# A change to a kernel

A Trainium2 kernel in raw Bass. Each change is traced through the code before it is run; then its result is given, and at the end why.

## The inputs

From the reference program:

~~~python
D_MODEL = 1024
BATCH = 1
SEQ = 512
DEPTH = 2
CHUNK = 64
N_MIXERS = 2
N_A_LAYERS = (DEPTH + 1) // 2
N_B_LAYERS = DEPTH // 2
RMS_EPS = 1e-6
A_HEADS = 16
A_HEAD_DIM = D_MODEL // A_HEADS
A_KV_RANK = D_MODEL // 4
A_IDX_HEADS = 8
A_IDX_DIM = 64
A_TOPK_MAX = 256
A_QBLOCK = 128
A_SPLITS = [A_HEADS * A_HEAD_DIM,
            A_HEADS * A_HEAD_DIM + A_KV_RANK,
            A_HEADS * A_HEAD_DIM + A_KV_RANK + A_IDX_HEADS * A_IDX_DIM,
            A_HEADS * A_HEAD_DIM + A_KV_RANK + A_IDX_HEADS * A_IDX_DIM + A_IDX_DIM]
A_IN_COLS = A_SPLITS[-1] + A_IDX_HEADS
B_K_HEADS = 8
B_V_HEADS = 16
B_HEAD_DIM = 128
B_CONV = 4
B_KEY_WIDTH = B_K_HEADS * B_HEAD_DIM
B_VAL_WIDTH = B_V_HEADS * B_HEAD_DIM
B_CONV_WIDTH = 2 * B_KEY_WIDTH + B_VAL_WIDTH
B_IN_COLS = B_CONV_WIDTH + B_VAL_WIDTH + 2 * B_V_HEADS
P_HEADS = 8
P_N_KEYS = 128
P_N_EXPERTS = P_N_KEYS * P_N_KEYS
P_QUERY_DIM = 256
P_HALF = P_QUERY_DIM // 2
P_TOPK = 16
P_TOKEN_BLOCK = 128
def setup_inputs(seed: int = 0) -> dict:
    key = jax.random.key(seed)
    ks = jax.random.split(key, 20)
    nrm = jax.random.normal
    D = D_MODEL
    dt = jnp.exp(jax.random.uniform(ks[10], (N_B_LAYERS, B_V_HEADS),
                                    minval=float(np.log(1e-3)), maxval=float(np.log(0.1))))
    return {
        "x": nrm(ks[0], (BATCH, SEQ, D), jnp.float32),
        "c": nrm(ks[1], (BATCH, D), jnp.float32),
        "a_w_in": nrm(ks[2], (N_A_LAYERS, D, A_IN_COLS)) * D ** -0.5,
        "a_kv_norm": 1.0 + 0.02 * nrm(ks[3], (N_A_LAYERS, A_KV_RANK)),
        "a_w_uk": nrm(ks[4], (N_A_LAYERS, A_KV_RANK, A_HEADS, A_HEAD_DIM)) * A_KV_RANK ** -0.5,
        "a_w_uv": nrm(ks[5], (N_A_LAYERS, A_KV_RANK, A_HEADS, A_HEAD_DIM)) * A_KV_RANK ** -0.5,
        "a_w_out": nrm(ks[6], (N_A_LAYERS, A_HEADS * A_HEAD_DIM, D)) * (A_HEADS * A_HEAD_DIM) ** -0.5,
        "b_w_in": nrm(ks[7], (N_B_LAYERS, D, B_IN_COLS)) * D ** -0.5,
        "b_conv": nrm(ks[8], (N_B_LAYERS, B_CONV, 1, B_CONV_WIDTH)) * B_CONV ** -0.5,
        "b_a_log": jnp.log(jax.random.uniform(ks[9], (N_B_LAYERS, B_V_HEADS), minval=1.0, maxval=16.0)),
        "b_dt_bias": dt + jnp.log(-jnp.expm1(-dt)),
        "b_out_norm": 1.0 + 0.02 * nrm(ks[11], (N_B_LAYERS, B_HEAD_DIM)),
        "b_w_out": nrm(ks[12], (N_B_LAYERS, B_VAL_WIDTH, D)) * B_VAL_WIDTH ** -0.5,
        "p_w_q": nrm(ks[13], (DEPTH, D, P_HEADS * P_QUERY_DIM)) * D ** -0.5,
        "p_sub_keys": nrm(ks[14], (DEPTH, P_HEADS, 2, P_N_KEYS, P_HALF)) * P_HALF ** -0.5,
        "p_u": nrm(ks[15], (DEPTH, P_N_EXPERTS, D)) * D ** -0.5,
        "p_v": nrm(ks[16], (DEPTH, P_N_EXPERTS, D)),
        "ada_w": nrm(ks[17], (DEPTH, D, 6 * D)) * (0.5 * D ** -0.5),
        "ada_b": 0.02 * nrm(ks[18], (DEPTH, 6 * D)),
        "final_norm": 1.0 + 0.02 * nrm(ks[19], (D,)),
    }
def setup_inputs(seed=0):
    import zlib
    import numpy as np
    out = dict(_drawn_inputs(seed))
    spreads = {}
    factors = {'a_kv_norm': 3.215, 'b_out_norm': 4.607, 'final_norm': 2.833}
    for name, (base, spread) in spreads.items():
        noise = np.random.default_rng([zlib.crc32(name.encode()), seed]).standard_normal(out[name].shape)
        drawn = base * np.exp(spread * noise) if base else spread * noise
        out[name] = __import__('jax').numpy.asarray(drawn.astype(out[name].dtype))
    for name, factor in factors.items():
        out[name] = (out[name] * factor).astype(out[name].dtype)
    return out
~~~

## The kernel

This version passes the check below. Parts that the changes do not touch are left out, as marked.

~~~python
import math
from contextlib import ExitStack, contextmanager
import concourse.bass as bass
from concourse import mybir
from concourse.alu_op_type import AluOpType as ALU
F32 = mybir.dt.float32
F32R = mybir.dt.float32r
BF16 = mybir.dt.bfloat16
U32 = mybir.dt.uint32
I32 = mybir.dt.int32
ACT = mybir.ActivationFunctionType
AX = mybir.AxisListType
ds = bass.ds
P = 128
T = 512
TT = T // P
D = 1024
KD = D // P
EPS = 1e-6
CHUNK = 64
HEADS, HD, RANK = 16, 64, 256
IH, ID = 8, 64
# ... lines 23 to 44 left out
KH, VH, BD = 8, 16, 128
# ... lines 46 to 62 left out
RING = 4
U_AHEAD = NK - U_LAST - 4 * (TD // 32)
ROWS_EARLY, ROWS_STEP = 32, 8
# ... lines 66 to 99 left out
        for i, per in self.loops:
# ... lines 101 to 103 left out
    def turn(self, key, by=1):
        v = self.now(key)
        self.n[key] = self.n.get(key, 0) + by
        return v
# ... lines 108 to 118 left out
def hybrid_trunk(nc, x_t, c_t, ada_w, ada_b, a_w_in, a_kv_norm, a_w_uk, a_w_uv, a_w_out, b_w_in, b_conv,
# ... lines 120 to 122 left out
    def sem(name):
        if name not in sems:
            sems[name] = ctx.enter_context(nc.semaphore(name))
        return sems[name]
    def sb(name, shape, dt=F32, where=None):
        return (where or ctx).enter_context(nc.sbuf_tensor(name, shape, dt))
    def dram(name, shape, dt=F32):
        return nc.dram_tensor(name, shape, dt).ap()
    with ctx:
        bank = [ctx.enter_context(nc.psum_tensor(f"bank{b}", [P, T], F32)) for b in range(8)]
        psum_full = [sem(f"psum_full{b}") for b in range(8)]
        psum_free = [sem(f"psum_free{b}") for b in range(8)]
# ... lines 135 to 140 left out
        ones = sb("ones", [P, P])
        eps = sb("eps", [P, 1])
# ... lines 143 to 147 left out
        part = ExitStack()
# ... lines 149 to 194 left out
        part = ExitStack()
# ... lines 196 to 213 left out
        I = sb("I", [P, TT, PM, TOPK], where=stage_)
# ... lines 215 to 249 left out
        part = ExitStack()
        stage_ = ExitStack()
        gs = sb("gs", [P, 2, 2, KD, P], F32R, where=stage_)
        stage_.close()
        us = sb("us", [P, 2, 4, TT, P], where=part)
        tri = sb("tri", [P, P], where=part)
# ... lines 256 to 261 stand in the diff
        stage_.close()
# ... lines 263 to 269 stand in the diff
        alog = sb("alog", [P, VH], where=solve_)
        dtb = sb("dtb", [P, VH], where=solve_)
        convw = sb("convw", [P, 2 * KH + VH, 4], where=solve_)
# ... lines 273 to 279 stand in the diff
        ktok = sb("ktok", [P, TT, P], where=solve_)
        pack = sb("pack", [P, 2, 5, T], where=solve_)
        amat = sb("amat", [P, 2, TT, P], where=solve_)
        solve_.close()
        solve_ = ExitStack()
        SA = sb("SA", [P, 2, HB, HB], where=solve_)
        X = sb("X", [P, 2, HB, HB], where=solve_)
        solve_.close()
        solve_ = ExitStack()
# ... lines 289 to 308 left out
        S = sb("S", [P, 2, 4, P], where=solve_)
        on = sb("on", [P, 2, 4, P], where=solve_)
        ssq = sb("ssq", [P, 2, 4], where=solve_)
        gw0 = sb("gw0", [P, 2, KD, P], F32R, where=solve_)
        solve_.close()
        solve_ = ExitStack()
# ... lines 315 to 326 left out
        a_dram = dram("a_scratch", [VH, TT, P, P])
        t_dram = dram("t_scratch", [2, 2 * VH * TT, 2, HB, HB])
# ... lines 329 to 342 left out
        pack_dram = dram("pack_scratch", [VH, P, 5, T])
# ... lines 344 to 370 left out
        marks = {}
        @block.tensor
        def _(pe):
# ... lines 374 to 376 left out
            def take(b):
                pe.wait_ge(psum_free[b], t.turn(b))
# ... lines 379 to 654 left out
            def peer(l):
# ... lines 656 to 721 left out
                for s in range(4):
                    pe.wait_ge(psum_full[s], t.now(s))
                    pe.sem_inc(sem(f"down_used{s}"), 1)
# ... lines 725 to 755 left out
            def deltanet():
                mark("gdn")
                mark("gdn_heads")
                for b in (2, 3, 7, 7):
                    marks["gdn_heads"][b] += 1
# ... lines 761 to 778 left out
                narrow_columns(7, sq[:, 0, :], 2 * VH)
                head_tile(1)
                pe.wait_ge(sem("gdn_from_dve"), 2)
                pe.wait_ge(sem("gdn_masks"), 3)
                g_all = graw.rearrange("p t h -> p (t h)")
                n = TT * VH
                take(2)
                nc.tensor.matmul(bank[2][:, 0:n], tri[:, :], g_all, start=True, stop=True)
                nc.tensor.matmul(bank[2][:, n:2 * n], ones[:, :], g_all, start=True, stop=True).then_inc(psum_full[2], 1)
                take(3)
                for tt in range(TT):
                    for r in (0, NARROW):
                        mm = nc.tensor.matmul(bank[3][r:r + VH, tt * P:(tt + 1) * P], graw[:, tt, :], tri[:, :],
                                              start=True, stop=True)
# ... lines 793 to 801 stand in the diff
                    take(2 + a)
                    n = 2 * i + a
                    nc.tensor.matmul(bank[2 + a][:, :], pick[:, n:n + 1].to_broadcast([P, P]), sums_[:, :],
# ... lines 805 to 811 stand in the diff
                            c = slice(tt * P, (tt + 1) * P)
                            mm = nc.tensor.matmul(bank[b][:, c], c_[:, 1, c], c_[:, rhs, c], start=True, stop=True)
                        mm.then_inc(psum_full[b], 1)
                def turn(b, i, tile):
                    take(b)
                    for tt in range(TT):
                        mm = nc.tensor.transpose(bank[b][:, tt * P:(tt + 1) * P], cy[:, i % 2, tile, tt * P:(tt + 1) * P],
                                                 ident[:, :])
                    mm.then_inc(psum_full[b], 1)
# ... lines 821 to 839 left out
                for g in range(SPLIT_GATES, VH):
# ... lines 841 to 846 left out
                def solve(m, s, h):
# ... lines 848 to 855 left out
                    for tt in range(TT):
                        c, q = slice(tt * P, (tt + 1) * P), slice(tt * CHUNK, (tt + 1) * CHUNK)
# ... lines 858 to 892 left out
                for n in range(STEPS):
                    g, tt, b = n // TT, n % TT, 2 + n % 2
                    c = slice(tt * P, (tt + 1) * P)
# ... lines 896 to 960 left out
        def _(sp):
            t = Tally(sp)
            for name, turn in FREE_AT_START.items():
                sp.sem_inc(sem(name), turn)
# ... lines 965 to 1042 left out
            def peer(l):
# ... lines 1044 to 1049 left out
                def load_keys(s, i):
                    n, h = t.turn(f"keys{s % 2}"), s % 2
                    sp.wait_ge(psum_full[4 + h], n + marks[f"router{l}"].get(4 + h, 0) - l * PM // 2)
# ... lines 1053 to 1064 left out
                for s in range(4):
                    if s == 2:
                        sp.wait_ge(sem("hx_ready"), KD * (2 * l + 2))
                        for h in range(2):
                            sp.wait_ge(psum_full[6 + h], marks[f"router{l}"].get(6 + h, 0) + 1)
# ... lines 1070 to 1080 left out
                per = {f"{name}{s}": 1 for name in ("raw", "gelu") for s in range(4)}
# ... lines 1082 to 1090 left out
                def block(par, n, first, last_block=True):
                    if last_block:
                        sp.wait_ge(sem("gst_ready"), t.turn("gst") + 1)
                        sp.sem_inc(sem("seen"), 1)
# ... lines 1095 to 1137 left out
                per = {f"{name}{s}": 2 for name in ("raw", "act") for s in range(4)} | {"gg0": 1, "gg1": 1}
# ... lines 1139 to 1144 left out
            def deltanet():
# ... lines 1146 to 1161 left out
                sp.dma_start(w_beta[:, :, :], tile_of(b_w_in, C_BETA, 2 * VH)).then_inc(sem("gdn_params"), 16)
# ... lines 1163 to 1168 left out
                def load_gate(g):
# ... lines 1170 to 1173 left out
                    sp.dma_start(gate_slot(g), tile_of(b_w_in, (2 * KH + VH + g) * P)).then_inc(gate_loaded(g)[0], 16)
# ... lines 1175 to 1182 left out
                    sp.wait_ge(sem("pack_ready"), 4 * n + 5)
# ... lines 1184 to 1204 left out
                        sp.dma_start(SA[u * CHUNK:(u + 1) * CHUNK, q, :, :], a_v[:, c, c]).then_inc(sem("SA_loaded"), 16)
# ... lines 1206 to 1306 left out
        def _(pool):
            nc.gpsimd.memset(cond[:, :, :], 0.0).then_inc(sem("cond_zero"), 1)
            nc.gpsimd.memset(eps[:, :], EPS).then_inc(sem("cond_zero"), 1)
            nc.gpsimd.memset(ones[:, :], 1.0).then_inc(sem("consts"), 1)
# ... lines 1311 to 1329 left out
            def ada_sums(n):
# ... lines 1331 to 1333 left out
                for step, width in enumerate((4, 2, 1)):
                    to = part[:, 0:width, :] if width > 1 else ada_sum(n).unsqueeze(1)
                    if step > 0:
                        pool.wait_ge(sem("ada_summed"), ada_summed(n - 1) + step)
                    nc.gpsimd.tensor_tensor(to, part[:, 0:width, :], part[:, width:2 * width, :], ALU.add
# ... lines 1339 to 1350 left out
            def step(ins):
                ins.then_inc(sem("pool_step"), 1)
                pool.wait_ge(sem("pool_step"), t.turn("pool_step") + 1)
# ... lines 1354 to 1398 left out
            def deltanet():
# ... lines 1400 to 1415 left out
                pool.sem_inc(sem("gdn_masks"), 3)
                head_low(2)
                pool.wait_ge(sem("gdn_masks"), 3)
                pool.wait_ge(sem("gdn_from_dve"), 4)
                wide = [P, TT, P]
                def column(of, n):
# ... lines 1422 to 1430 stand in the diff
                        pool.wait_ge(sem(f"pack_stored{a}"), 16 * i + 16)
                        for f, by in ((1, bege), (2, ekd)):
                            nc.gpsimd.tensor_tensor(pack[:, a, f, :].rearrange("p (t c) -> p t c", c=P), ktok[:, :, :],
                                                    column(by, 2 * i + a), ALU.mult).then_inc(sem("pack_ready"), 1)
                        nc.gpsimd.tensor_tensor(pack[:, a, 3, :], cy[:, i % 2, 0, :], eG[:, a, :], ALU.mult
                                                ).then_inc(sem("pack_ready"), 1)
                        pool.wait_ge(sem("attn_raw"), 2 * i + a + 2)
                        at = pack[:, a, 4, :].rearrange("p (t c) -> p t c", c=P)
                        nc.gpsimd.tensor_tensor(at, at, tri[:, :].unsqueeze(1).to_broadcast(wide), ALU.mult
                                                ).then_inc(sem("pack_ready"), 1)
# ... lines 1441 to 1454 left out
                def weight_low(s):
                    pool.wait_ge(sem(f"high_done{s}"), marks["gdn_out"].get(f"split{s}", 0) + 1)
# ... lines 1457 to 1467 left out
            def add_squares(n, times):
                for k in range(1, KD - 1):
                    pool.wait_ge(sem("squares"), KD * n + k + 1)
                    nc.gpsimd.tensor_tensor(hT[:, 0, :], hT[:, 0, :], hT[:, k, :], ALU.add
# ... lines 1472 to 1481 left out
        def _(act):
# ... lines 1483 to 1485 left out
            def full(b):
                act.wait_ge(psum_full[b], t.turn(b) + 1)
            def step(ins):
                ins.then_inc(sem("act_step"), 1)
                act.wait_ge(sem("act_step"), t.turn("act_step") + 1)
# ... lines 1491 to 1505 left out
            def norm(stage, gain=None, l=0, sh=0, sc=0, split=None, x_block=None, prelude=None, ahead=None):
# ... lines 1507 to 1513 left out
                full(2)
                n = T if stage == "norm0" else TT
                nc.scalar.activation(rstd[:, 0:n], bank[2][:, 0:n], ACT.Sqrt, scale=1.0 / D, bias=eps[:, 0:1]
# ... lines 1517 to 1525 left out
                for k in range(KD):
                    act.wait_ge(sem("hn_ready"), t.turn("hn") + 1)
                    if gain is None:
                        ins = nc.scalar.activation(hT[:, k, :], hT[:, k, :], ACT.Identity,
                                                   bias=mods[:, l, sh + k:sh + k + 1], scale=mods[:, l, sc + k:sc + k + 1])
# ... lines 1531 to 1538 left out
                if split is not None:
                    high_of_input(KD - 1)
                    act.sem_inc(sem("h_ready"), KD)
# ... lines 1542 to 1545 left out
            def attention():
# ... lines 1547 to 1557 left out
                act.sem_inc(psum_free[0], 1)
# ... lines 1559 to 1564 left out
                nc.scalar.activation(widx[:, :, :], bank[1][:, 0:TT * IH].rearrange("p (t h) -> p t h", h=IH), ACT.Copy,
                                     scale=(IH ** -0.5) * (ID ** -0.5)).then_inc(sem("mixer_ready"), 1)
                act.wait_ge(sem("mixer_ready"), 3)
                act.sem_inc(psum_free[1], 1)
                for m in range(4):
# ... lines 1570 to 1573 left out
                    act.sem_inc(psum_free[b], 1)
# ... lines 1575 to 1607 left out
                act.sem_inc(sem("qkv_ready"), 1)
                def exponentials(m):
# ... lines 1610 to 1612 left out
                    for a in range(2):
                        s = 2 * (m % 4) + a
                        nc.scalar.activation(prob[:, s, 0:N], lg[:, 2 * (m % 2) + a, 0:N], ACT.Exp, bias=nmx[:, s:s + 1],
                                             scale=HD ** -0.5, accum_out=rowsum[:, s:s + 1]).then_inc(sem("exp_ready"), 1)
# ... lines 1617 to 1662 left out
            def peer(l, high):
# ... lines 1664 to 1675 left out
                per = {0: 1, 1: 1, 2: 1, 3: 1, 4: 2, 5: 2, "top0": 2, "top1": 2, "raw0": 1, "raw1": 1, "raw2": 1, "raw3": 1}
# ... lines 1677 to 1683 left out
                def activations(s):
# ... lines 1685 to 1688 left out
                    act.sem_inc(sem(f"gelu_done{s}"), 1)
                per = {k: 1 for s in range(4) for k in (s, f"raw{s}", f"out_{s}")}
# ... lines 1691 to 1700 left out
                for n, dst in enumerate((gT[:, :], iT[:, 0, P:], iT[:, 1, P:])):
# ... lines 1702 to 1704 left out
                    act.sem_inc(psum_free[4 + n], 1)
# ... lines 1706 to 1710 left out
                def gate_values(a, first):
                    act.wait_ge(sem("hot_ready"), t.turn("hot") + 1)
                    for j in range(4):
                        ins = nc.scalar.activation(oh[:, a, 1, j, :], oh[:, a, 1, j, :], ACT.Copy, scale=gT[:, ds(first + j, 1)])
                    ins.then_inc(sem("oh2_ready"), 1)
                with t.loop(TD // GB // 2, {k: v * 4 for k, v in per.items()} | {6: 16, 7: 16, "out0": 1, "out1": 1, "hot": 32}) as o:
                    for par in range(2):
                        act.wait_ge(sem(f"gst_stored{par}"), t.turn(f"out{par}") * 64 + 64)
                        with t.loop(2, per | {6: 4, 7: 4, "hot": 8}) as i:
# ... lines 1720 to 1728 left out
                        act.sem_inc(sem("gst_ready"), 1)
# ... lines 1730 to 1751 left out
                per = {f"{name}{s}": 1 for name in ("raw", "down", "w_high") for s in range(4)}
                with t.loop(NK // 4 - 2, per | {"gated": 4}):
# ... lines 1754 to 1772 left out
            def deltanet():
                sync("gdn")
                def first_tap(i, j):
                    full(j % 2)
                    if j == 0 and i >= 2:
                        act.wait_ge(sem("pack_ready"), 8 * (i - 1) + 1)
                    tile = (i, KH + i, 2 * KH + 2 * i, 2 * KH + 2 * i + 1)[j]
                    nc.scalar.activation(cy[:, i % 2, j, :], bank[j % 2][:, :], ACT.Copy, scale=convw[:, tile, 3:4]
                                         ).then_inc(sem("first_tap"), 1)
                head_high(2)
                evac(7, sq[:, 0, :])
# ... lines 1784 to 1786 left out
                full(7)
                ba = bank[7][:, 0:TT * 2 * VH].rearrange("p (t c) -> p t c", c=2 * VH)
                step(nc.scalar.activation(beta, ba[:, :, 0:VH], ACT.Sigmoid))
                step(nc.scalar.activation(alog[:, :], alog[:, :], ACT.Exp))
                act.sem_inc(sem("gdn_from_act"), 1)
                act.wait_ge(sem("gdn_from_dve"), 1)
                step(nc.scalar.activation(gtmp[:, 1, :, :], gtmp[:, 0, :, :], ACT.Abs))
                step(nc.scalar.activation(gtmp[:, 1, :, :], gtmp[:, 1, :, :], ACT.Exp, scale=-1.0))
                nc.scalar.activation(gtmp[:, 1, :, :], gtmp[:, 1, :, :], ACT.Ln, bias=1.0).then_inc(sem("gdn_from_act"), 1)
                nc.scalar.activation(pick[:, :], stacked[:, :], ACT.Copy).then_inc(sem("sums_split"), 1)
                full(3)
                act.wait_ge(sem("gdn_masks"), 3)
                for r in (NARROW, 0):
                    nc.scalar.activation(sums_[r:r + VH, :], bank[3][r:r + VH, :], ACT.Copy).then_inc(sem("sums_high"), 1)
                act.wait_ge(sem("gdn_from_dve"), 3)
                nc.scalar.activation(eg, gcum, ACT.Exp)
                nc.scalar.activation(ekd, gtmp[:, 2, :, :], ACT.Exp)
                nc.scalar.activation(decay_last[:, :, :], gtmp[:, 1, :, :], ACT.Exp).then_inc(sem("gdn_from_act"), 1)
                act.wait_ge(sem("gdn_from_dve"), 4)
                sync("gdn_heads")
# ... lines 1807 to 1814 stand in the diff
                    c = cy[:, i % 2, j, :]
                    act.wait_ge(psum_free[j % 2], marks["gdn_heads"][j % 2] + 2 * i + j // 2 + 1)
                    ins = nc.scalar.activation(c, c, ACT.Silu)
                    if j < 2:
                        step(ins)
                        nc.scalar.activation(sq[:, j, :], c, ACT.Square).then_inc(sem("mixer_squares"), 1)
# ... lines 1821 to 1830 stand in the diff
                    b, n = 2 + a, 2 * i + a
                    full(b)
                    for tt in range(TT):
                        c = slice(tt * P, (tt + 1) * P)
                        nc.scalar.activation(eD[:, a, tt, :], bank[b][:, c], ACT.Relu,
                                             bias=gtmp[:, 0, tt, n:n + 1])
                        ins = nc.scalar.activation(eDT[:, a, tt, :], bank[b][:, c], ACT.Relu,
                                                   bias=gcum[:, tt, n:n + 1], scale=-1.0)
                    step(ins)
                    for x in (eD, eDT):
                        flat = x[:, a, :, :].rearrange("p t c -> p (t c)")
                        nc.scalar.activation(flat, flat, ACT.Exp, scale=-1.0)
                    nc.scalar.activation(eG[:, a, :], bank[b][:, :], ACT.Exp).then_inc(psum_free[b], 1)
                def keys_by_token():
                    full(4)
# ... lines 1846 to 1848 left out
                    act.sem_inc(sem("ktok_ready"), 1)
                def gate_out(n):
                    if n < SPLIT_GATES - 2:
                        head_high(4 * KH + 2 + n)
                    full(n % 2)
                    nc.scalar.activation(OT[:, n, :], bank[n % 2][:, :], ACT.Silu).then_inc(psum_free[n % 2], 1)
                for i in range(KH + 1):
# ... lines 1856 to 1860 left out
                        silu(i - 1, 3)
                        keys_by_token()
                    if i < KH:
                        tile_in(i, 1)
                        silu(i, 0)
# ... lines 1866 to 1871 stand in the diff
                for n in range(1, VH):
                    gate_out(n)
                sync("gdn_groups")
                def solve_out(m, s, h):
                    b, x = 5 + solve_number(m, s, h) % 3, 2 * (m % 2) + h
                    full(b)
# ... lines 1878 to 1892 left out
                def squares(n):
                    full(2 + n % 2)
                    for a in range(4):
                        ins = nc.scalar.activation(rstd[:, a * P:(a + 1) * P], bank[2 + n % 2][:, a * P:(a + 1) * P],
                                                   ACT.Square, accum_out=ssq[:, n % 2, a:a + 1])
# ... lines 1898 to 1905 stand in the diff
                            solve_out(m, s, h)
                base = marks["gdn_groups"]
                after = marks["gdn_out"]
                def weight_high(m, s):
# ... lines 1910 to 1915 left out
                def output_high(g, first=0, last=TT):
                    act.wait_ge(psum_free[4], base[4] + TT * g + last)
                    c = slice(first * P, last * P)
# ... lines 1919 to 1941 left out
            nc.scalar.activation(cond[:, :, 0:1], c_in[:, :].unsqueeze(2), ACT.Silu).then_inc(sem("columns_ready"), 1)
# ... lines 1943 to 1959 left out
        def _(dve):
# ... lines 1961 to 1963 left out
            def full(b):
                dve.wait_ge(psum_full[b], t.turn(b) + 1)
            def step(ins):
                ins.then_inc(sem("dve_step"), 1)
                dve.wait_ge(sem("dve_step"), t.turn("dve_step") + 1)
            def carry():
                dve.sem_inc(sem("seen"), 1)
            def modulations(b, nth, first, last, scales):
# ... lines 1972 to 1975 left out
                step(nc.vector.tensor_tensor(flat[:, first:last], bank[b][:, first:last], added[:, first:last], ALU.add))
                for c in scales:
                    ins = nc.vector.scalar_tensor_tensor(flat[:, c:c + KD], bank[b][:, c:c + KD], 1.0, added[:, c:c + KD],
                                                         ALU.add, ALU.add)
                ins.then_inc(psum_free[b], 1)
                dve.wait_ge(psum_free[b], nth)
                dve.sem_inc(sem("mods_ready"), 1)
            def norm(stage, nth, to=None, between=None):
                sync(stage)
                dve.wait_ge(psum_free[2], t.turn(2) + 1)
                if nth == 0:
                    step(nc.vector.reciprocal(rstd[:, :], rstd[:, :]))
                else:
                    nc.vector.reciprocal(rstd[:, 0:TT], rstd[:, 0:TT]).then_inc(sem("columns_ready"), 1)
                    full(2)
# ... lines 1991 to 1996 left out
                for k in range(KD):
                    nc.vector.tensor_tensor(hT[:, k, :], xT[:, k, :], inverse, ALU.mult).then_inc(sem("hn_ready"), 1)
                    if to is not None and k >= behind:
                        low_of_input(k - behind)
                if nth > 0:
                    dve.wait_ge(sem("hn_ready"), KD * (nth + 1))
                    dve.sem_inc(psum_free[2], 1)
# ... lines 2004 to 2008 left out
            def attention():
# ... lines 2010 to 2088 left out
                def maxima(m):
# ... lines 2090 to 2093 left out
                    for a in range(2):
# ... lines 2095 to 2097 left out
                        nc.vector.tensor_tensor_reduce(lg[:, b, 0:N], bank[b][:, 0:N], maskb[:, tt, 0:N], 1.0, TAKEN,
                                                       ALU.add, ALU.max, mx[:, s + a:s + a + 1]).then_inc(psum_free[b], 1)
# ... lines 2100 to 2103 left out
                def normalise(m):
                    tt, s = m % TT, 2 * (m % 4)
                    N = (tt + 1) * P
                    dve.wait_ge(sem("exp_ready"), 2 * m + 2)
                    nc.vector.reciprocal(rinv[:, s:s + 2], rowsum[:, s:s + 2]).then_inc(sem("rinv_ready"), 1)
                    dve.wait_ge(sem("rinv_ready"), m + 1)
                    for a in range(2):
                        nc.vector.tensor_scalar(prob[:, s + a, 0:N], prob[:, s + a, 0:N], rinv[:, s + a:s + a + 1], None,
                                                ALU.mult).then_inc(sem("prob_ready"), 1)
# ... lines 2113 to 2135 left out
                for m in range(KD):
                    s = m % 2
                    full(s)
                    nc.vector.scalar_tensor_tensor(xT[:, m, :], bank[s][:, :], mods[:, 0, G_M + m:G_M + m + 1], xT[:, m, :],
                                                   ALU.mult, ALU.add).then_inc(psum_free[s], 1)
# ... lines 2141 to 2144 left out
            def x_updated():
# ... lines 2146 to 2148 left out
                dve.sem_inc(sem("x_ready"), 1)
            def peer(l):
                sync(f"router{l}")
                if l == 0:
                    dve.wait_ge(psum_full[6], marks["router0"].get(6, 0) + 2)
                    nc.vector.tensor_tensor(mods[:, 1, 0:G_M], bank[6][:, 0:G_M], mods[:, 1, 0:G_M], ALU.add
                                            ).then_inc(psum_free[6], 1)
                with t.loop(PM // 4, {4: 2, 5: 2, "dve_step": 16}) as i:
                    for m in range(4):
# ... lines 2158 to 2168 left out
                        dve.sem_inc(sem(f"scores_used{s}"), 1)
# ... lines 2170 to 2260 left out
                dve.sem_inc(sem("rows_stage"), 1)
# ... lines 2262 to 2294 left out
                def one_hots(a, first):
                    dve.wait_ge(psum_full[6 + a], t.turn(6 + a))
                    four = [P, 2, 4, P]
                    nc.vector.tensor_tensor(oh[:, a, :, :, :], iota[:, :].unsqueeze(1).unsqueeze(1).to_broadcast(four),
                                            iT[:, :, ds(first, 4)].unsqueeze(3).to_broadcast(four), ALU.is_equal
                                            ).then_inc(sem("hot_ready"), 1)
                t.turn("split0")
                per = {f"{name}{s}": 1 for name in ("split",) for s in range(4)} | {f"row{r}": ROWS_STEP // RING for r in range(RING)} | {"row": ROWS_STEP}
                with t.loop(TD // 32, per | {6: 4, 7: 4, "dve_step": 1}) as i:
# ... lines 2304 to 2314 left out
                dve.sem_inc(sem("rows_stage"), 1)
                step(nc.vector.memset(xtok[:, :], 0.0))
                dve.wait_ge(sem("exps"), 2 * l + 2)
                step(nc.vector.tensor_tensor(gtok[:, :], gtok[:, :], dots[:, :], ALU.mult))
                sync(f"down{l}")
                def gate(s, par):
                    dve.wait_ge(sem(f"act_loaded{s}"), t.turn(f"act{s}") * 16 + 16)
                    dve.wait_ge(sem("w_ready"), t.now("gated") + 1)
                    nc.vector.tensor_tensor(wp[:, s % 2, :].rearrange("p (b t) -> p b t", t=GB),
                                            ua[:, s, :].rearrange("p (b t) -> p b t", t=GB), gg[:, par, :, s, :],
                                            ALU.mult).then_inc(sem("gated"), 1)
                    dve.wait_ge(sem("gated"), t.turn("gated") + 1)
                    dve.sem_inc(sem(f"act_used{s}"), 1)
# ... lines 2328 to 2331 left out
                def add_row(r, column):
                    dotted()
                    dve.wait_ge(sem(f"row_loaded{r}"), t.turn(f"row{r}") * 16 + 16)
                    nc.vector.scalar_tensor_tensor(xtok[:, :], rows[:, r, :], column, xtok[:, :], ALU.mult, ALU.add
                                                   ).then_inc(sem("row_used"), 1)
                    t.turn("row")
                per = {f"{name}{s}": 2 for name in ("split", "act") for s in range(4)} | {f"row{r}": 2 for r in range(RING)} | {"row": 8}
                with t.loop(NK // 8, per | {"gg0": 1, "gg1": 1, "gated": 8, "w_high": 8}) as i:
                    for par in range(2):
                        dve.wait_ge(sem(f"gg_loaded{par}"), t.turn(f"gg{par}") * 16 + 16)
                        for s in range(4):
                            gate(s, par)
                            if s == 3:
                                dve.sem_inc(sem(f"gg_used{par}"), 1)
# ... lines 2346 to 2349 left out
                dve.sem_inc(sem("rows_stage"), 1)
                for j in range(KD):
                    full(j)
                    nc.vector.scalar_tensor_tensor(xT[:, j, :], bank[j][:, :], mods[:, l, G_F + j:G_F + j + 1], xT[:, j, :],
                                                   ALU.mult, ALU.add).then_inc(psum_free[j], 1)
            def deltanet():
                sync("gdn")
                dve.wait_ge(sem("gdn_params"), 80)
                def conv(i, j):
                    c, x = cy[:, i % 2, j, :], bank[j % 2]
                    tile = (i, KH + i, 2 * KH + 2 * i, 2 * KH + 2 * i + 1)[j]
                    dve.wait_ge(sem("first_tap"), 4 * i + j + 1)
                    for w in range(3):
                        late = 3 - w
                        ins = nc.vector.scalar_tensor_tensor(c[:, late:], x[:, 0:T - late], convw[:, tile, w:w + 1],
                                                             c[:, late:], ALU.mult, ALU.add)
# ... lines 2366 to 2370 left out
                full(7)
                dve.wait_ge(sem("gdn_from_act"), 1)
                ba = bank[7][:, 0:TT * 2 * VH].rearrange("p (t c) -> p t c", c=2 * VH)
                rows = [P, TT, VH]
                nc.vector.tensor_tensor(gtmp[:, 0, :, :], ba[:, :, VH:2 * VH], dtb[:, :].unsqueeze(1).to_broadcast(rows),
                                        ALU.add).then_inc(psum_free[7], 1)
                dve.wait_ge(psum_free[7], t.now(7))
                dve.sem_inc(sem("gdn_from_dve"), 1)
                step(nc.vector.tensor_scalar(gtmp[:, 2, :, :], gtmp[:, 0, :, :], 0.0, None, ALU.max))
                dve.wait_ge(sem("gdn_from_act"), 2)
                step(nc.vector.tensor_tensor(gtmp[:, 1, :, :], gtmp[:, 1, :, :], gtmp[:, 2, :, :], ALU.add))
                nc.vector.scalar_tensor_tensor(graw, gtmp[:, 1, :, :], -1.0, alog[:, :].unsqueeze(1).to_broadcast(rows),
                                               ALU.mult, ALU.mult).then_inc(sem("gdn_from_dve"), 1)
                full(2)
                n = TT * VH
# ... lines 2386 to 2389 left out
                dve.sem_inc(sem("gdn_from_dve"), 1)
                step(nc.vector.tensor_scalar(gtmp[:, 0, :, :], gcum, -1.0, None, ALU.mult))
                dve.wait_ge(sem("sums_high"), 2)
                c = slice(NARROW, NARROW + VH)
                nc.vector.tensor_tensor(sums_[c, :], bank[3][c, :], sums_[c, :].bitcast(F32), ALU.subtract
                                        ).then_inc(sem("sums_split"), 1)
# ... lines 2396 to 2402 stand in the diff
                    s = n % 4
                    high, low = head_weights(n)
# ... lines 2405 to 2418 stand in the diff
                    dve.wait_ge(sem("BS_ready"), 2 * i + 2)
                    for a in range(2):
                        dve.wait_ge(psum_free[2 + a], t.turn(2 + a) + 1)
                        dve.wait_ge(sem(f"amat_stored{a}"), 16 * i + 16)
                        step(nc.vector.tensor_tensor(flat(amat[:, a, :, :]), bank[6][:, :], flat(eD[:, a, :, :]), ALU.mult))
                        nc.vector.tensor_tensor(flat(amat[:, a, :, :]), flat(amat[:, a, :, :]), flat(BS[:, a, :, :]),
                                                ALU.mult).then_inc(sem("amat_ready"), 1)
                        dve.wait_ge(sem(f"pack_stored{a}"), 16 * i + 16)
                        nc.vector.tensor_tensor(pack[:, a, 4, :], bank[7][:, :], flat(eDT[:, a, :, :]), ALU.mult
                                                ).then_inc(sem("attn_raw"), 1)
                    dve.wait_ge(sem("attn_raw"), 2 * i + 3)
                    dve.sem_inc(psum_free[6], 1)
                    dve.sem_inc(psum_free[7], 1)
                def values(i, a):
                    full(5)
                    dve.wait_ge(sem(f"pack_stored{a}"), 16 * i + 16)
                    nc.vector.tensor_tensor(pack[:, a, 0, :].rearrange("p (t c) -> p t c", c=P),
                                            bank[5][:, :].rearrange("p (t c) -> p t c", c=P),
                                            beta[:, :, 2 * i + a:2 * i + a + 1].to_broadcast([P, TT, P]), ALU.mult
                                            ).then_inc(psum_free[5], 1)
                    dve.wait_ge(psum_free[5], t.now(5))
                    dve.sem_inc(sem("pack_v"), 1)
                for i in range(KH + 1):
# ... lines 2442 to 2445 left out
                        decayed(i - 1)
                    if i < KH:
                        conv(i, 1)
                    if i > 0:
# ... lines 2450 to 2456 stand in the diff
                    head_low(4 * KH + n)
                for s in range(2):
                    t.turn(f"act{s}")
                dve.wait_ge(sem("pack_ready"), 8 * KH + 1)
# ... lines 2461 to 2463 left out
                dve.wait_ge(sem("SA_loaded"), 64)
                low_ahead = {7: 5, 13: 6, 18: 7}
                for r in range(1, HB):
# ... lines 2467 to 2469 left out
                    step(nc.vector.tensor_tensor(pr, SA[:, :, r, 0:r].unsqueeze(2).to_broadcast([P, 2, r, r]),
                                                 X[:, :, 0:r, 0:r], ALU.mult))
                    step(nc.vector.tensor_reduce(X[:, :, 0:r, r], pr, AX.X, ALU.add))
                dve.sem_inc(sem("X_ready"), 1)
# ... lines 2474 to 2478 left out
                def solve_out(m, s, h):
# ... lines 2480 to 2483 left out
                    full(b)
                    small = bank[b][0:CHUNK, 0:TT * CHUNK].rearrange("p (t c) -> p t c", c=CHUNK)
                    if s == 1:
                        ins = nc.vector.tensor_tensor(Qs[:, x, :, :].rearrange("p t c -> p (t c)"),
                                                      PTb[:, p, h, :, :].rearrange("p t c -> p (t c)"), bank[b][:, :],
                                                      ALU.add)
                    elif s == 2:
                        ins = nc.vector.tensor_tensor(T64[:, x, :, :], Pb[0:CHUNK, p, h, :, 0:CHUNK], small, ALU.add)
                    else:
                        upper = Qs[0:CHUNK, x, :, CHUNK:P]
                        ins = nc.vector.tensor_tensor(upper, upper, small, ALU.add)
# ... lines 2495 to 2498 left out
                def normalise(n):
                    full(2 + n % 2)
                    dve.wait_ge(sem("std_ready"), n + 1)
                    step(nc.vector.reciprocal(ssq[:, n % 2, :], ssq[:, n % 2, :]))
                    nc.vector.tensor_tensor(on[:, n % 2, :, :], bank[2 + n % 2][:, :].rearrange("p (a c) -> p a c", c=P),
                                            ssq[:, n % 2, :].unsqueeze(2).to_broadcast([P, 4, P]), ALU.mult
                                            ).then_inc(psum_free[2 + n % 2], 1)
                def gated_outputs(n):
                    g, tt = n // TT, n % TT
                    full(4)
                    to = OT[:, 4 * g:4 * g + 4, tt * P:(tt + 1) * P]
                    nc.vector.scalar_tensor_tensor(to, bank[4][:, :].rearrange("p (a c) -> p a c", c=P), onorm[:, 0:1], to,
                                                   ALU.mult, ALU.mult).then_inc(psum_free[4], 1)
# ... lines 2512 to 2515 left out
                for n in range(STEPS):
                    g, tt = n // TT, n % TT
                    if tt > 0:
                        full(0)
# ... lines 2520 to 2524 left out
                    if tt < TT - 1:
                        full(1)
                        if tt > 0:
                            dve.wait_ge(psum_free[1], t.now(1) - 1)
                        for a in range(4):
# ... lines 2530 to 2532 left out
                            else:
                                ins = nc.vector.scalar_tensor_tensor(to, S[:, n % 2, a, :],
                                                                     decay_last[:, tt, 4 * g + a:4 * g + a + 1],
                                                                     added, ALU.mult, ALU.add)
                        ins.then_inc(psum_free[1], 1)
                    if n > 0:
                        normalise(n - 1)
# ... lines 2540 to 2544 left out
                def last_low(first, last, nth):
                    c = slice(first * P, last * P)
# ... lines 2547 to 2549 left out
                def weight_low(m, s):
                    dve.wait_ge(sem(f"high_done{s}"), marks["gdn_out"].get(f"split{s}", 0) + m + 1)
# ... lines 2552 to 2558 left out
                for m in range(KD):
# ... lines 2560 to 2562 left out
                    nc.vector.scalar_tensor_tensor(xT[:, m, :], bank[m % 2][:, :], mods[:, 1, G_M + m:G_M + m + 1], xT[:, m, :],
                                                   ALU.mult, ALU.add).then_inc(psum_free[m % 2], 1)
# ... lines 2565 to 2622 left out
~~~

## The check

Each version is built for the chip and then run in the instruction-level simulator with its race detector on. The run must end, and the outputs must be finite and agree with the reference within bounds. A version can fail by a data race, a semaphore race, a deadlock, NaN or inf, wrong values, a read of memory that it has not written, or a refusal by the build. The simulator fills memory that was never written with NaN and refuses most reads of bytes that still belong to an earlier tile. The race detector takes semaphore waits and drains, with what follows from them, as order. Queue order serves between TensorE's matmuls and transposes, except in the row-tile case below; on another engine it does not order a compute instruction's write after an earlier compute instruction's read, whatever the distance. It also counts as data races, when nothing orders them, two engines on one PSUM bank and 32-partition quadrant, reads included; two matmuls from different row tiles of one tiling mode into one bank and quadrant; and two Pool instructions in which different Q7 cores both read or both write the same 16 partitions, the cores being counted from each operand's start partition. A wait on an engine's compute instruction covers its earlier compute instructions. Most reads of SBUF or PSUM bytes last written under another tensor's name are refused, padding included.

## Change 1, to the kernel above

~~~diff
--- before.py
+++ after.py
@@ -256,6 +256,9 @@
         strict = sb("strict", [P, P], where=part)
         decay_last = sb("decay_last", [P, TT, VH], where=part)
         onorm = sb("onorm", [P, 1], where=part)
+        oeps = sb("oeps", [P, TT, VH], where=part)
+        betak = sb("betak", [P, TT, VH], where=part)
+        kstd = sb("kstd", [P, TT], where=part)
         w_beta = sb("w_beta", [P, KD, 2 * VH], where=part)
         stage_ = ExitStack()
         hw = sb("hw", [P, 4, 2, KD, P], F32R, where=stage_)
@@ -263,7 +266,7 @@
         OT = sb("OT", [P, VH, T], where=part)
         solve_ = ExitStack()
         sq = sb("sq", [P, 2, T], where=solve_)
-        rn = sb("rn", [P, 2, T], where=solve_)
+        BS = sb("BS", [P, 2, TT, P], where=solve_)
         gstat = sb("gstat", [P, 6, TT, VH], where=solve_)
         graw, gcum, eg, ekd, beta, bege = (gstat[:, n, :, :] for n in range(6))
         gtmp = sb("gtmp", [P, 3, TT, VH], where=solve_)
@@ -273,7 +276,6 @@
         cy = sb("cy", [P, 2, 4, T], where=solve_)
         pick = sb("pick", [P, NARROW], F32R, where=solve_)
         sums_ = sb("sums", [P, T], F32R, where=solve_)
-        BS = sb("BS", [P, 2, TT, P], where=solve_)
         eD = sb("eD", [P, 2, TT, P], where=solve_)
         eDT = sb("eDT", [P, 2, TT, P], where=solve_)
         eG = sb("eG", [P, 2, T], where=solve_)
@@ -793,9 +795,13 @@
                 mm.then_inc(psum_full[3], 1)
                 def length(i, q):
                     pe.wait_ge(sem("mixer_squares"), 2 * i + q + 1)
-                    take(5 + q)
-                    nc.tensor.matmul(bank[5 + q][:, :], ones[:, :], sq[:, q, :], start=True, stop=True
-                                     ).then_inc(psum_full[5 + q], 1)
+                    if q == 0:
+                        take(5)
+                    for tt in range(TT):
+                        mm = nc.tensor.matmul(bank[5][:, TT * q + tt:TT * q + tt + 1], sq[:, q, tt * P:(tt + 1) * P],
+                                              ones[:, 0:1], start=True, stop=True)
+                    if q == 1:
+                        mm.then_inc(psum_full[5], 1)
                 def decays(i, a):
                     if i == 0 and a == 0:
                         pe.wait_ge(sem("sums_split"), 2)
@@ -805,7 +811,7 @@
                                      start=True, stop=True).then_inc(psum_full[2 + a], 1)
                 def similarities(i):
                     c_ = cy[:, i % 2, :, :]
-                    pe.wait_ge(sem("qk_ready"), 2 * i + 2)
+                    pe.wait_ge(sem("mixer_squares"), 2 * i + 2)
                     for b, rhs in ((6, 1), (7, 0)):
                         take(b)
                         for tt in range(TT):
@@ -1422,9 +1428,10 @@
                     return of[:, :, n:n + 1].to_broadcast(wide)
                 def betas(i):
                     pool.wait_ge(sem("amat_ready"), 2 * i + 1)
+                    pool.wait_ge(sem("lengths_ready"), i + 1)
                     for a in range(2):
                         nc.gpsimd.tensor_tensor(BS[:, a, :, :], strict[:, :].unsqueeze(1).to_broadcast(wide),
-                                                column(beta, 2 * i + a), ALU.mult).then_inc(sem("BS_ready"), 1)
+                                                column(betak, 2 * i + a), ALU.mult).then_inc(sem("BS_ready"), 1)
                 def packed(i):
                     pool.wait_ge(sem("ktok_ready"), i + 1)
                     for a in range(2):
@@ -1807,8 +1814,6 @@
                 t.turn(0)
                 def tile_in(i, j):
                     first_tap(i, j)
-                    if j == 2:
-                        roots(i)
                     if 4 * i + j + 3 < 4 * KH + 2:
                         head_high(4 * i + j + 3)
                 def silu(i, j):
@@ -1821,10 +1826,11 @@
                     else:
                         ins.then_inc(sem("v_silu"), 1)
                 def roots(i):
-                    for q, per in ((0, 3), (1, 2)):
-                        act.wait_ge(psum_full[5 + q], marks["gdn_heads"].get(5 + q, 0) + per * i + 1)
-                        nc.scalar.activation(rn[:, q, :], bank[5 + q][:, :], ACT.Sqrt, bias=eps[:, 0:1]
-                                             ).then_inc(psum_free[5 + q], 1)
+                    act.wait_ge(psum_full[5], marks["gdn_heads"].get(5, 0) + 3 * i + 1)
+                    if i > 0:
+                        act.wait_ge(sem("lengths_ready"), i)
+                    nc.scalar.activation(kstd[:, :], bank[5][:, TT:2 * TT], ACT.Sqrt, bias=eps[:, 0:1]
+                                         ).then_inc(sem("kstd_ready"), 1)
                 def exponentials(i, a):
                     act.wait_ge(sem("attn_raw"), 2 * i + 1)
                     act.wait_ge(sem("pack_ready"), 8 * i + 1)
@@ -1866,6 +1872,7 @@
                         silu(i, 1)
                         tile_in(i, 2)
                         silu(i, 2)
+                        roots(i)
                         exponentials(i, 0)
                         tile_in(i, 3)
                         exponentials(i, 1)
@@ -1898,8 +1905,11 @@
                     ins.then_inc(sem("o_squares"), 1)
                 def deviations(n):
                     act.wait_ge(sem("o_squares"), n + 1)
-                    nc.scalar.activation(ssq[:, n % 2, :], ssq[:, n % 2, :], ACT.Sqrt, scale=1.0 / BD, bias=eps[:, 0:1]
-                                         ).then_inc(sem("std_ready"), 1)
+                    g, tt = n // TT, n % TT
+                    for a in range(4):
+                        ins = nc.scalar.activation(ssq[:, n % 2, a:a + 1], ssq[:, n % 2, a:a + 1], ACT.Sqrt, scale=1.0 / BD,
+                                                   bias=oeps[:, tt, 4 * g + a:4 * g + a + 1])
+                    ins.then_inc(sem("std_ready"), 1)
                 for s in range(SOLVES):
                     for m in range(2):
                         for h in range(2):
@@ -2396,7 +2406,7 @@
                 dve.wait_ge(sem("sums_split"), 2)
                 dve.sem_inc(psum_free[3], 1)
                 dve.wait_ge(sem("gdn_from_act"), 3)
-                nc.vector.tensor_tensor(bege, beta, eg, ALU.mult).then_inc(sem("gdn_from_dve"), 1)
+                dve.sem_inc(sem("gdn_from_dve"), 1)
                 sync("gdn_heads")
                 flat = lambda x: x.rearrange("p t c -> p (t c)")
                 def head_low(n):
@@ -2405,14 +2415,18 @@
                     dve.wait_ge(sem(f"high_done{s}"), marks["gdn"][f"split{s}"] + n // 4 + 1)
                     nc.vector.tensor_tensor(low, w_ring[:, n % 2, :, :], high.bitcast(F32), ALU.subtract
                                             ).then_inc(sem(f"split_done{s}"), 1)
-                def normalise(i):
-                    for q in range(2):
-                        dve.wait_ge(psum_free[5 + q], t.turn(5 + q) + 1)
-                    step(nc.vector.reciprocal(rn[:, :, :], rn[:, :, :]))
-                    q, k = cy[:, i % 2, 0, :], cy[:, i % 2, 1, :]
-                    nc.vector.scalar_tensor_tensor(q, q, BD ** -0.5, rn[:, 0, :], ALU.mult, ALU.mult
-                                                   ).then_inc(sem("qk_ready"), 1)
-                    nc.vector.tensor_tensor(k, k, rn[:, 1, :], ALU.mult).then_inc(sem("qk_ready"), 1)
+                def lengths(i):
+                    full(5)
+                    dve.wait_ge(sem("kstd_ready"), i + 1)
+                    pair, both = slice(2 * i, 2 * i + 2), [P, TT, 2]
+                    nc.vector.tensor_scalar(oeps[:, :, pair], bank[5][:, 0:TT].unsqueeze(2).to_broadcast(both), EPS, EPS * BD,
+                                            ALU.add, ALU.mult).then_inc(psum_free[5], 1)
+                    step(nc.vector.reciprocal(kstd[:, :], kstd[:, :]))
+                    per_key = kstd[:, :].unsqueeze(2).to_broadcast(both)
+                    step(nc.vector.tensor_tensor(beta[:, :, pair], beta[:, :, pair], per_key, ALU.mult))
+                    step(nc.vector.tensor_tensor(betak[:, :, pair], beta[:, :, pair], per_key, ALU.mult))
+                    nc.vector.tensor_tensor(bege[:, :, pair], betak[:, :, pair], eg[:, :, pair], ALU.mult
+                                            ).then_inc(sem("lengths_ready"), 1)
                 def decayed(i):
                     full(6)
                     full(7)
@@ -2450,7 +2464,7 @@
                         values(i - 1, 1)
                     if i < KH:
                         conv(i, 2)
-                        normalise(i)
+                        lengths(i)
                         conv(i, 3)
                         head_low(4 * i + 5)
                 for n in (3, 4):
~~~

### Trace

1. The hunks in order.
 - Allocation: `oeps`, `betak` (256 bytes per partition each) and `kstd` (16 bytes) join `part`. `rn` goes, and `BS` takes its place after `sq`.
 - PE `length`: eight N=1 matmuls into bank 5 columns 0..7, with one take and one `psum_full[5]` increment. Bank 6 is no longer used for lengths.
 - PE `similarities`: waits on `mixer_squares` instead of `qk_ready`.
 - Pool `betas`: reads `betak` after `lengths_ready`.
 - ACT: `roots` moves after `silu(i, 2)` and writes `kstd`. `deviations` takes a per-head bias from `oeps`.
 - DVE: the early `bege` product becomes a bare `sem_inc`, and `normalise(i)` becomes `lengths(i)`.

2. Space and overlay. `rn` was 2*512*4 = 4096 bytes, and `BS` is 2*4*128*4 = 4096. So `sq` through `sums_` keep their offsets within the group, `eD` and later tensors drop by 4096, and the base rises by about 528. The SBUF total cannot be formed; this group becomes shorter. `SA`, the next tensor at this start, now lies over `BS` bytes. Can its DMA overwrite `BS` too soon? `SA` comes from `a_v`, the scratch holding `amat`. The last `BS` read is the instruction carrying `amat_ready`, and a store of `amat` must follow it before the load. The store lines are left out, but the data dependence is the old one. `oeps`, needed after `solve_` closes, sits in `part` and survives.

3. Bank 5 operands. `sq[:, q, tt*P:(tt+1)*P]` is lhsT [128 features, 128 tokens] and `ones[:, 0:1]` is rhs, so the output is [128 tokens, 1], both fp32. Columns are 0..3 for q and 4..7 for k. Does each `start=True` spoil the other columns? The Trainium skill's PSUM page says `first_mm` clears the written bits of the bank, not the data. Nothing accumulates here, so all eight sums stand.

4. Bank 5 counts. Per i there is one length use and two `values` uses, three in all. ACT waits for mark + 3i + 1: i=0 gives 1, i=4 gives 13, i=7 gives 22. DVE runs `values(i - 1, 1)` before `lengths(i)`, so `full(5)` reaches the same numbers. Could a value transpose fall between `length(i,0)` and `length(i,1)`, which has no take? The old `per` of 3 places all values of i-1 before `length(i,0)`, and values of i come after `length(i,1)` in PE's loop order, which is left out. The increment sits on the last k matmul, and matmuls complete in program order, so q's columns are covered as well.

5. Bank 6 counts. PE took it twice per i, ACT freed one use and DVE the other, and DVE turned its tally twice. Now PE takes it in `similarities` only, DVE turns it in `decayed` only, and `dve.sem_inc(psum_free[6], 1)` frees it. All three drop to one, and the later marks come from PE's tally, so `5 + ... % 3` in `solve_out` still agrees.

6. Sharing bank 5 between readers. ACT reads columns 4..7 and increments `kstd_ready`. DVE does `full(5)`, then `wait_ge(sem("kstd_ready"), i + 1)`, then reads columns 0..3 with `.then_inc(psum_free[5], 1)`. ACT has therefore finished before DVE starts, and PE's next `take(5)` follows both. No collision is left.

7. `kstd` reuse. ACT's write for i=1 waits `lengths_ready` >= 1. That increment rides on the `bege` product, issued after the `betak` step completed, the last reader of `kstd`. For i=0 there is no prior reader. The in-place reciprocal and both products are wrapped in `step`, so each DVE read-after-write has a semaphore wait.

8. Removed waits. `qk_ready` ordered q and k for `similarities`. Now the last writer of both is ACT's Silu, wrapped in `step` before the Square that increments `mixer_squares`; 2i+2 covers both tiles. Later key transposes follow on PE's queue. Pool's read of `cy` q is behind `ktok_ready`, which ACT raises later. The rewrite of `cy` at i>=2 still waits `pack_ready` 8(i-1)+1. Rewriting `sq` for i+1 needs PE to have read i: `roots(i)` waited on bank 5's full count, which closes it.

9. The bare `sem_inc` for `gdn_from_dve` 4. A sequencer increment does not signal completion of earlier DVE work that DVE has not itself waited for or drained. What must be complete is `gtmp[:, 0]`, made by a `step`, the `sums_` tail, awaited through `sums_split` 2, and ACT's `eg`/`ekd`, awaited through `gdn_from_act` 3. `bege` is no longer among them. The readers of value 4 lose nothing.

10. `bege` and `betak` across engines. Pool's `betas(i)` waits `lengths_ready` i+1. `packed(i)` reads `bege` after `ktok_ready` i+1; ACT got there past `silu(i, 3)`, which needs `conv(i, 3)`, issued on DVE after `lengths(i)`. Does DVE's write of pair i race with Pool still reading pair i-1? Columns 2i, 2i+1 against 2i-2, 2i-1 are disjoint elements. Besides `lengths(i)` itself, the in-place `beta` has only DVE `values(i, a)` left as a printed reader in the loop.

11. Deadlock. In trip i, DVE finishes `conv(i, 2)`, which frees ACT's `silu(i, 2)`, then `roots(i)`, then DVE's `lengths(i)`, then `conv(i, 3)`; ACT's `tile_in(i, 3)` is after `roots`. `exponentials(i, 0)` waits for `attn_raw` and `pack_ready` of i-1 but comes after `roots(i)`. If Pool issues `betas(i)` before `packed(i-1)`, `lengths(i)` still needs nothing of `packed(i-1)`. `head_high(4i+5)` precedes `silu(i, 2)`, and DVE's matching `head_low` comes later. No cycle shows.

12. Arithmetic. Row scaling `betak` = beta/|k|^2 gives a matrix similar to the original through D = diag|k|, so its inverse is D^-1 T D. Values scaled by beta/|k|, and keys by beta*eg/|k|^2, yield u/|k| and w/|k|. The state update and attention multiply by raw k, which restores the unit key. Raw q scales the output by c, with c^2 = BD(|q|^2 + EPS). The norm then needs EPS*c^2 = (|q|^2 + EPS)*(EPS*BD), exactly the `tensor_scalar`. `deviations` uses `oeps[:, tt, 4g+a]` for step n = 4g+tt, with scale 1/BD, which matches.

13. Operand rules. The `tensor_scalar` has one PSUM input, broadcast, and writes SBUF. ACT's bias is a [P,1] SBUF column. `ssq` squares are awaited by `o_squares`, and `std_ready` on the fourth Sqrt covers the earlier three. Pool touches SBUF only.

14. Weighing. No fault was found. The riskiest new access is bank 5 read by both ACT and DVE in one use; `wait_ge(sem("kstd_ready"), i + 1)` closes it. The remaining doubt is the overlay of unprinted later tensors over the shifted `eD`..`amat`, and unprinted lines naming `rn` or `qk_ready`. The forecast is a pass.

Verdict before the run: it passes the check (chance of passing: 81 in 100).

### Result

The version passed the check. It also gave the right result on a Trainium2 chip.

## Why change 1 passed

A near version failed with a data race:

~~~text
RaceCondition: Single-core race (core 0)
WRITE(SA) without proper synchronization with prior op READ(gstat) which is Pool instruction #491, but this WRITE is only synchronized with Pool instructions through #490. The current op is SDMA packets on HWDGE queue of SP (qSPDynamicHW) engines 0,1,2,3,4,5,6,7,8,9,10,11,12,13,14,15 (#737 on engine 0).
Prior Instruction I-11325 :  PL TensorTensor wait:S[pack_stored0]>=128 out=[dt.float32@pack_set+512:[[5120, 128], [1, 512]]] in=[dt.float32@ktok_set:[[512, 128], [1, 512]], dt.float32@gstat_set+334:[[384, 128], [16, 4], [0, 128]]] op=AluOpType.mult  update:S[pack_ready]++1
[cut]
~~~

From that version to this one:

~~~diff
--- before.py
+++ after.py
@@ -259,4 +259,5 @@
         oeps = sb("oeps", [P, TT, VH], where=part)
         betak = sb("betak", [P, TT, VH], where=part)
+        kstd = sb("kstd", [P, TT], where=part)
         w_beta = sb("w_beta", [P, KD, 2 * VH], where=part)
         stage_ = ExitStack()
@@ -266,5 +267,5 @@
         solve_ = ExitStack()
         sq = sb("sq", [P, 2, T], where=solve_)
-        kstd = sb("kstd", [P, TT], where=solve_)
+        BS = sb("BS", [P, 2, TT, P], where=solve_)
         gstat = sb("gstat", [P, 6, TT, VH], where=solve_)
         graw, gcum, eg, ekd, beta, bege = (gstat[:, n, :, :] for n in range(6))
@@ -276,5 +277,4 @@
         pick = sb("pick", [P, NARROW], F32R, where=solve_)
         sums_ = sb("sums", [P, T], F32R, where=solve_)
-        BS = sb("BS", [P, 2, TT, P], where=solve_)
         eD = sb("eD", [P, 2, TT, P], where=solve_)
         eDT = sb("eDT", [P, 2, TT, P], where=solve_)
~~~

The change could most easily have broken in the address overlay. `SA` is allocated after `solve_` closes, where `sq` began. The SP queue fills it by DMA while Pool may still be in `packed(7)`.

In the passing version, `BS = sb("BS", [P, 2, TT, P], where=solve_)` stands directly after `sq` and takes 4096 bytes, as `rn` did. `gstat` therefore still starts 8192 bytes in, as before. `SA` may cover `BS`: the DVE product that increments `amat_ready` reads `BS` last, and the `amat` it produces feeds the scratch that `SA` loads.

The near version put only `kstd`, 16 bytes of data, between `sq` and `gstat`, so `SA` reached `gstat`. Its message names WRITE(SA) against READ(gstat) by Pool #491. Offset 334 is 5*64 + 14, which is `bege`, column 14. With `pack_stored0`>=128 that is `packed(7)`, a=0. The DMA was ordered after Pool only through #490.

The rule comes from the message: a DMA write into reused bytes needs an order after the last read of them. `HB` and the DMA's waits are not printed.

The trace in hindsight. The forecast was right. Step 2 decided it: `BS` replaces `rn` byte for byte, so `sq` through `sums_` keep their offsets, and `SA` over `BS` is ordered by the `amat` data. It stopped short of the near fault: it asked only about `BS` and did not ask whether `SA` could reach `gstat`, still read by `packed`. Step 14 named bank 5 as riskiest, which `kstd_ready` does close.

528, 4096, 22 and the scaling in step 12 recount. Step 2 rested on left-out lines, the stores of `amat` and the waits before the printed `SA` load, and parts of steps 4 and 11 on left-out loop order. The pass settles step 14's doubts for the simulator: later overlays, and lines naming `rn` or `qk_ready`. The stated chip run gave the right result.

To carry over. When a change removes or swaps a tensor in a group whose bytes are reused, recompute which old tensors the next group's DMA target now covers, and check that its DMA is ordered after the last read of each, on every engine.
